# A change to a kernel

A Trainium2 kernel in raw Bass for eight cores. Each change is traced through the code before it is run; then its result is given, and at the end why.

## The inputs

From the reference program:

~~~python
D_MODEL = 1024
BATCH = 8
SEQ = 2048
DEPTH = 2
A_DILATION_PAIRS = ((128, 1), (512, 4), (2048, 16))
A_GROUPS = len(A_DILATION_PAIRS)
A_HEADS = 4
A_HEAD_DIM = 128
A_QK_WIDTH = A_GROUPS * A_HEADS * A_HEAD_DIM
A_OUT_WIDTH = A_HEADS * A_HEAD_DIM
A_BLOCK = 128
ROPE_THETA = 10000.0
NEG_INF = -1e30
B_WIDTH = 512
B_KERNEL = 31
C_WIDTH = D_MODEL
C_KERNEL = 3
FFN_HIDDEN = -(-8 * D_MODEL // (3 * 256)) * 256
PLE_DIM = 256
N_EVEN = (DEPTH + 1) // 2
N_ODD = DEPTH // 2
DN_ALPHA = float((2 * DEPTH) ** 0.25)
DN_BETA = float((8 * DEPTH) ** -0.25)
LN_EPS = 1e-5
EVEN_IN_WIDTH = 3 * A_QK_WIDTH + 2 * B_WIDTH
EVEN_OUT_WIDTH = A_OUT_WIDTH + B_WIDTH
kernel_name = "hybrid_dilated_attn_conformer_shortconv_deepnorm"
def setup_inputs(seed: int = 0) -> dict:
    key = jax.random.key(seed)
    ks = jax.random.split(key, 19)
    d = D_MODEL
    def nrm(k, shape, scale):
        return jax.random.normal(k, shape, jnp.float32) * scale
    return {
        "x": nrm(ks[0], (BATCH, SEQ, d), 1.0),
        "p": nrm(ks[1], (DEPTH, BATCH, SEQ, PLE_DIM), 1.0),
        "even_w_in": nrm(ks[2], (N_EVEN, d, EVEN_IN_WIDTH), d ** -0.5),
        "even_w_out": nrm(ks[3], (N_EVEN, EVEN_OUT_WIDTH, d), EVEN_OUT_WIDTH ** -0.5 * DN_BETA),
        "conf_conv_w": nrm(ks[4], (N_EVEN, B_KERNEL, B_WIDTH), B_KERNEL ** -0.5),
        "conf_conv_b": nrm(ks[5], (N_EVEN, B_WIDTH), 0.02),
        "conf_ln_g": 1.0 + nrm(ks[6], (N_EVEN, B_WIDTH), 0.02),
        "conf_ln_b": nrm(ks[7], (N_EVEN, B_WIDTH), 0.02),
        "odd_w_in": nrm(ks[8], (N_ODD, d, 3 * C_WIDTH), d ** -0.5),
        "odd_conv_w": nrm(ks[9], (N_ODD, C_KERNEL, C_WIDTH), C_KERNEL ** -0.5),
        "odd_w_out": nrm(ks[10], (N_ODD, C_WIDTH, d), C_WIDTH ** -0.5 * DN_BETA),
        "ln_mix_g": 1.0 + nrm(ks[11], (DEPTH, d), 0.02),
        "ln_mix_b": nrm(ks[12], (DEPTH, d), 0.02),
        "ln_ffn_g": 1.0 + nrm(ks[13], (DEPTH, d), 0.02),
        "ln_ffn_b": nrm(ks[14], (DEPTH, d), 0.02),
        "ffn_w_in": nrm(ks[15], (DEPTH, d, 2 * FFN_HIDDEN), d ** -0.5),
        "ffn_w_out": nrm(ks[16], (DEPTH, FFN_HIDDEN, d), FFN_HIDDEN ** -0.5 * DN_BETA),
        "ple_w_proj": nrm(ks[17], (DEPTH, PLE_DIM, d), PLE_DIM ** -0.5),
        "ple_w_gate": nrm(ks[18], (DEPTH, d, d), d ** -0.5),
    }
~~~

## The kernel

This version passes the check below. Parts that the changes do not touch are left out, as marked.

~~~python
import numpy as np
import concourse.bass as bass
import concourse.mybir as mybir
from concourse.bass_utils import run_bass_kernel_spmd
F32 = mybir.dt.float32
BF16 = mybir.dt.bfloat16
AF = mybir.ActivationFunctionType
ALU = mybir.AluOpType
T = 2048
D = 1024
NT = 16
FF = 2816
# ... lines 13 to 17 left out
K = 1024
BASE = 16512
R_A = BASE
R_B = R_A + 64 * K
R_C = R_B + 32 * K
R_C_SZ = 50 * K
R_W1 = R_C + R_C_SZ
RING = R_W1 + 16 * K
MISC = RING + 16 * K
# ... lines 27 to 72 left out
ms28 ms29 cast1 xt0 ms30 mb13 ms31 mb14 xt1 sq6 cast2 xt2 sq7 cast3 sq8 mb15 sq9 xt3 sq10 cast4 xt4 cast5 cast6 si0
# ... lines 74 to 109 left out
def listed(text):
    out = []
    for word in text.split():
        kind = word.rstrip("0123456789.")
        numbers = tuple(int(n) for n in word[len(kind):].split("."))
        out.append((kind, numbers if len(numbers) > 1 else numbers[0]))
# ... lines 116 to 118 left out
def build():
# ... lines 120 to 122 left out
    x_d = din("x", [T, D])
# ... lines 124 to 127 left out
    ewout_d = din("even_w_out", [128, 8, D])
# ... lines 129 to 135 left out
    owout_d = din("odd_w_out", [128, 8, D])
    lmg_d = din("ln_mix_g", [2, D])
    lmb_d = din("ln_mix_b", [2, D])
    lfg_d = din("ln_ffn_g", [2, D])
    lfb_d = din("ln_ffn_b", [2, D])
    fwin_d = din("ffn_w_in", [2, NF, 128, 8, 256])
    fwout_d = din("ffn_w_out", [2, 128, NF, D])
    pwp_d = din("ple_w_proj", [2, 128, 2, D])
    pwg_d = din("ple_w_gate", [2, 128, 8, D])
    rope_d = din("rope", [4, 64, 2, 512])
    out_d = nc.dram_tensor("out", [T, D], F32, kind="ExternalOutput").ap()
    scr = [nc.dram_tensor("scr%d" % hp, [T, 3 - hp, 256], F32, kind="Internal").ap() for hp in range(2)]
    xs = nc.dram_tensor("xs", [32, 128, D], BF16, kind="Internal").ap()
    scs = [nc.dram_tensor("scs%d" % hp, [2, T, 4], F32, kind="Internal").ap() for hp in range(2)]
    def sb(name, shape, dt, off):
        return nc.alloc_sbuf_tensor_at(name, list(shape), dt, offset=off)
    def sb2(name, shape, dt, off, step):
        return [sb("%s%d" % (name, i), shape, dt, off + i * step) for i in range(2)]
    x_tok = sb("x_tok", [128, NT, D], F32, R_A)
# ... lines 155 to 161 left out
    xf = [sb("xf0", [128, 8, 512], F32, R_A + 40 * K), sb("xf1", [128, 8, 512], F32, R_C + 16640)]
    wf = [sb("wf0", [128, 8, 256], F32, R_A + 56 * K), sb("wf1", [128, 8, 256], F32, R_C + 16640 + 16 * K)]
    Wglu = sb("Wglu", [128, 8, 1024], BF16, R_C)
    Zt = sb("Zt", [128, 64, 130], BF16, R_C)
    WmixE = sb("WmixE", [128, 8, D], BF16, R_C)
    Z = sb("Z", [128, 64, 16, 8], BF16, R_C + 16640)
    Zn = sb("Zn", [128, 16, 512], BF16, R_C)
    attnT = sb("attnT", [128, 4, T], BF16, R_C + 16640)
    th = sb("th", [128, 1024], F32, R_C + 16640 + 8 * K)
    yh = sb("yh", [128, 1024], F32, R_C + 16640 + 12 * K)
    L0 = sb2("La", [128, 3, 256], F32, R_C + 16640 + 8 * K, 3 * K)
    L0a = sb("La2", [128, 2, 256], F32, R_C + 16640 + 14 * K)
    Wt = sb2("Wt", [128, 8, 3, 128], BF16, R_C + 16640 + 16 * K, 6 * K)
    base = sb("base", [128, 384], BF16, R_C + 16640 + 28 * K)
    convT = sb("convT", [128, 4, T], BF16, R_C + 16640 + 16 * K)
    off_tail = R_C + 16640 + 32 * K
# ... lines 178 to 184 left out
    hTf = sb("hTf", [128, 4, T], BF16, R_C)
    hTq = sb("hTq", [128, 6, 512], BF16, R_C)
    ringx = sb2("ringx", [128, 8, 256], BF16, R_C + 8 * K, 4 * K)
    Wpg = sb("Wpg", [128, 8, D], BF16, R_C + 16 * K)
    Wpp = sb("Wpp", [128, 2, D], BF16, R_C + 32 * K)
    lnp2 = sb("lnp2", [128, 2, D], F32, R_C + 36 * K)
    sigt1 = sb("sigt1", [128, D], F32, R_C + 44 * K)
    yT = sb("yT", [128, 8, T], BF16, R_C)
    ub = sb2("ub", [128, 2 + T], F32, R_C + 32 * K, 8224)
    ube = [sb("ube0", [128, 2 + T], F32, R_W1 + 4 * K), sb("ube1", [128, 2 + T], F32, R_C + 8 * K - 32)]
    Wmix = sb("Wmix", [128, 8, D], BF16, R_W1)
    Wfo = sb2("Wfo", [128, 4, D], BF16, R_W1, 8 * K)
    ring = [sb("ring%d" % i, [128, 8, 256], BF16, RING + i * 4 * K) for i in range(4)]
    wqkv = ring + sb2("wx", [128, 8, 256], BF16, R_A + 32 * K, 4 * K)
    cursor = [MISC]
    def misc(name, shape, dt):
        n = int(np.prod(shape[1:])) * (4 if dt == F32 else 2)
        t_ = sb(name, shape, dt, cursor[0])
        cursor[0] += (n + 31) // 32 * 32
        return t_
    ident = misc("ident", [128, 128], BF16)
    identf = misc("identf", [128, 128], F32)
    dlt = misc("dlt", [128, 8], BF16)
    maskf = misc("maskf", [128, 256], F32)
    clg = misc("clg", [128, 4], F32)
    clb = misc("clb", [128, 4], F32)
    ocw = misc("ocw", [128, 8, 3], F32)
    off_dg0 = cursor[0]
    sgt = [misc("sgt%d" % i, [128, 512], F32) for i in range(2)]
    ctmp = [misc("ctmp%d" % i, [128, 512], F32) for i in range(2)]
    off_dg1 = cursor[0]
# ... lines 216 to 221 stand in the diff
    ccbB = sb("ccbB", [128, 512], F32, off_dg1)
    ext = sb2("ext", [128, 8, 256], BF16, off_dg1, 4 * K)
    L0b = sb("La3", [128, 256], F32, off_dg1)
# ... lines 225 to 231 stand in the diff
    L1 = [sb("Lb%d" % i, [128, 4, 2, 256], F32, R_A + o * K) for i, o in enumerate((8, 16, 40, 48))]
    cst = sb("cst", [128, 16, 6], F32, cursor[0] + 4 * K + 512)
# ... lines 234 to 239 stand in the diff
    mhalf, warm = mhalf2[:, 0:1], mhalf2[:, 1:2]
    ST = misc("ST", [128, 6, 16, 4], F32)
    assert cursor[0] <= 229376, cursor[0]
    PD = [nc.alloc_psum_tensor("pd%d" % i, [128, 1024], F32) for i in range(3)]
    PTB = [nc.alloc_psum_tensor("ptb%d" % i, [128, 1024], BF16) for i in range(2)]
    def half(i):
        return PD[i // 2][:, (i % 2) * 512:(i % 2) * 512 + 512]
    sem = nc.alloc_semaphore
    pool_const, dve_const, d_prm = sem("pool_const"), sem("dve_const"), sem("d_prm")
    d_ring = [sem("d_ring%d" % i) for i in range(4)]
    d_x = [sem("d_x%d" % i) for i in range(8)]
    d_xf = [[sem("d_xf%d%d" % (b, i)) for i in range(4)] for b in range(2)]
    d_wf, act_cx, dve_cw = [sem("d_wf%d" % i) for i in range(6)], sem("act_cx"), sem("dve_cw")
    d_rope = [(sem("d_rope0"), 32), (sem("d_rope1"), 16), (d_wf[0], 32), (d_wf[1], 32)]
    act_rc = sem("act_rc")
# ... lines 255 to 270 left out
    d_wmix, d_lnp1, d_lnp1b, d_lnp2 = sem("d_wmix"), sem("d_lnp1"), sem("d_lnp1b"), sem("d_lnp2")
# ... lines 272 to 274 left out
    act_cast1, pe_tr1, act_xT1 = sem("act_cast1"), sem("pe_tr1"), sem("act_xT1")
    d_wfo = [sem("d_wfo%d" % i) for i in range(2)]
    d_rx = [sem("d_rx%d" % i) for i in range(2)]
    d_ple = sem("d_ple")
    pe_fi, act_silu, dve_h = sem("pe_fi"), sem("act_silu"), sem("dve_h")
    pe_fo, dve_acc, dve_bn2, dve_mv2 = sem("pe_fo"), sem("dve_acc"), sem("dve_bn2"), sem("dve_mv2")
    pool_rs2, dve_xg2, dve_aff2, dve_x3 = sem("pool_rs2"), sem("dve_xg2"), sem("dve_aff2"), sem("dve_x3")
    act_cast2, dve_x2T = sem("act_cast2"), sem("dve_x2T")
    d_xs, d_xb = ([sem("d_%s%d" % (n, i)) for i in range(2)] for n in ("xs", "xb"))
    d_p = [sem("d_p%d" % i) for i in range(2)]
    pe_gate, act_sig, pe_proj, dve_sig = sem("pe_gate"), sem("act_sig"), sem("pe_proj"), sem("dve_sig")
    act_cast3, pe_tr3, act_xT3 = sem("act_cast3"), sem("pe_tr3"), sem("act_xT3")
    d_out = [sem("d_out%d" % i) for i in range(4)]
    dve_ub0, pe_ob, pe_oc, pe_oh = sem("dve_ub0"), sem("pe_ob"), sem("pe_oc"), sem("pe_oh")
    d_ext = [sem("d_ext%d" % i) for i in range(2)]
# ... lines 290 to 295 stand in the diff
    PE_ORDER, ACT_ORDER, DVE_ORDER, POOL_ORDER, SP_ORDER = orders()
    LEAD = [(u % 4, u // 4) for u in range(16)]
    AMID = {8: 0, 10: 1, 12: 2, 14: 3}
    def end_units(s):
        n = s - NT + 4
        return [n] if NT <= s < NT + 4 else []
    def layer_order(l):
        if l == 0:
            out = [{"oc": ("mo", v, 0)}.get(k) or ("in",) + LEAD[v] for k, v in PE_ORDER if k in ("oc", "in")]
        else:
            out = []
            for s in range(NT + 8):
                if s < NT:
                    out.append(("mo", s, 0))
                    if s in AMID:
                        out.append(("in",) + LEAD[AMID[s]])
                out += [("in",) + LEAD[n] for n in end_units(s)]
                if s >= 3 and s - 3 < NT:
                    out.append(("tr1", s - 3, 0))
            out += [("in",) + LEAD[n] for n in range(8, 16)]
        for pi in range(4):
            if pi:
                out += [("in", f, tc) for f in range(*FG[pi]) for tc in range(4)]
            out += [("out", pi, t) for t in range(NT)]
        for c in range(5):
            q = c - 1
            if c < 4:
                for f in range(*FG[4]):
                    out.append(("in", f, c))
                    if q >= 0 and f >= 18:
                        out.append(("tr2", 4 * q + f - 18, 0))
                    if l == 0 and c >= 2 and f in (16, 20, 21):
                        out.append(("tr3", 4 * (q - 1) + {16: 1, 20: 2, 21: 3}[f], 0))
# ... lines 329 to 336 stand in the diff
                t = 4 * q + i
                if l == 1 and t == NT - 1:
# ... lines 339 to 353 stand in the diff
    TURNS = [[u for u in o if u[0][:2] != "tr"] for o in ORDER]
    SCORED = sum(k == "oc" or k == "in" for k, v in PE_ORDER[:PE_ORDER.index(("s", 47))])
    def pairs_of(turns, late, first):
        pairs, held = {}, [(first + i) % 3 for i in range(3)]
        for i, u in enumerate(turns):
            p = next(p for p in held if p != 2 or i >= late)
            held.remove(p)
            held.append(p)
            pairs[u] = p
        return pairs
    PAIR = [pairs_of(TURNS[0], SCORED, 0)]
    PAIR.append(pairs_of(TURNS[1], 0, (PAIR[0]["odb", 0, 3] + 72) % 3))
    FORMER = [{u: next((w for w in t[:i][::-1] if PAIR[l][w] == PAIR[l][u]), None) for i, u in enumerate(t)} for l, t in
              enumerate(TURNS)]
    ODD0 = PAIR[0]["odb", 0, 3]
# ... lines 369 to 371 left out
    def freed(l, u):
# ... lines 373 to 376 left out
            return dve_h, 88 * l + IN_NO[a, b] + 1
        if kind == "out":
            return dve_acc, 80 * l + 16 * a + b + 1
        if kind == "gate":
            return act_sig, 16 * l + a + 1
        if kind == "proj":
            return dve_sig, 16 * l + a + 1
        return (dve_u if kind == "od" else dve_y), OD_NO[a, b] + 1
    def odd_half(n, w):
        return half((2 * ODD0 + 3 * (n - 8) + w) % 6)
    def hidden_tile(l, f, tc):
        i = LEAD.index((f, tc)) if f < 4 else 16
        if i < 4:
            return pT[i // 2][:, i % 2, :]
        if l == 0 and i < 8:
# ... lines 392 to 397 stand in the diff
        if 20 <= k < 28:
            return pe_ob, 32 if k == 27 else 24 if k >= 24 else 16 if k == 23 else 8
        l = int(k >= 28)
        return pe_fi, 88 * l + max(IN_NO[k - FK[l], tc] for tc in range(4)) + 1
    def h_done(l, pi, tc):
        return 88 * l + max(IN_NO[f, tc] for f in range(*FG[pi])) + 1
    BANK0 = [u for u in PE_ORDER if u[0] in ("z", "cb", "mb", "t")]
    BEFORE = dict(zip(BANK0[1:], BANK0))
    def rows_of(m):
        hp, t = divmod(m, 16)
        if hp:
            return [Uk[t // 2][:, t % 2, :], L1[t // 4][:, t % 4, 0, :], L1[t // 4][:, t % 4, 1, :]], d_l1[t // 4], 16
        if t % 3 == 2:
            return [L0a[:, 0, :], L0a[:, 1, :], L0b[:]], d_l0[2], 32 * (t // 3 + 1)
        return [L0[t % 3][:, g, :] for g in range(3)], d_l0[t % 3], 16 * (t // 3 + 1)
# ... lines 413 to 431 left out
    def tensor_program(pe):
# ... lines 433 to 687 left out
        def odd_back(t):
# ... lines 689 to 693 left out
            transpose_tile(castd[t % 2], 1, 8).then_inc(pe_tr3, 1)
# ... lines 695 to 742 left out
        def layer_tail(l):
# ... lines 744 to 746 left out
            for kind, a, b in ORDER[l][32 * (1 - l):]:
# ... lines 748 to 751 left out
                elif kind == "tr2":
                    continue
                elif kind == "tr3":
                    odd_back(a)
                elif kind == "mo":
                    t = a
                    if t % 4 == 0:
                        pe.wait_ge(dve_y, 29 + t // 4)
                    if t < 3:
                        pe.wait_ge(dve_u, (31, 32, 32)[t])
                        pe.wait_ge(dve_y, (29, 31, 32)[t])
# ... lines 763 to 770 left out
                elif kind == "out":
# ... lines 772 to 780 left out
                    elif t % 4 == 0:
                        pe.wait_ge(dve_h, h_done(l, pi, t // 4))
                    turns = [(hf, ff) for hf in range(2) for ff in range(nf)]
                    if fresh:
                        turns = [(hf, ff) for hf in range(2) for ff in range(5)] + [(0, 5), (1, 5)]
                    for hf, ff in turns:
                        if fresh and (hf, ff) == (0, 5):
                            pe.wait_ge(dve_h, h_done(l, pi, t // 4))
                        ht = hidden_tile(l, FG[pi][0] + ff, t // 4)[:, t % 4 * 128:(t % 4 + 1) * 128]
                        wo = Wfo[pi % 2][:, ff, :] if pi < 4 else Wfo[ff // 4][:, ff % 4, :]
                        mm = pe.matmul(bank[:, hf * 512:(hf + 1) * 512], lhsT=ht, rhs=wo[:, hf * 512:(hf + 1) * 512],
                                       start=(ff == 0), stop=(ff == nf - 1))
                    mm.then_inc(pe_fo, 1)
                elif kind == "gate":
                    t = a
# ... lines 796 to 802 stand in the diff
                                           rhs=Wpg[:, c, hf * 512:(hf + 1) * 512], start=(c == 0), stop=(c == 7))
                        if l == 1 and t == NT - 1:
                            mm.then_inc(pe_gate, 1)
                    if l == 0 or t < NT - 1:
                        mm.then_inc(pe_gate, 1)
                elif kind == "proj":
                    t = a
                    q = t // 4
                    pe.wait_ge(d_p[q % 2], 16 * (2 * l + q // 2 + 1))
                    for hf in range(2):
                        for c in range(2):
                            mm = pe.matmul(bank[:, hf * 512:(hf + 1) * 512],
                                           lhsT=pT[q % 2][:, c, (t % 4) * 128:(t % 4 + 1) * 128],
                                           rhs=Wpp[:, c, hf * 512:(hf + 1) * 512], start=(c == 0), stop=(c == 1))
                    mm.then_inc(pe_proj, 1)
                elif kind == "od":
# ... lines 819 to 823 left out
                elif kind == "odb":
                    j, tc = a, b
                    odd_third(2, OD_NO[j, tc], j, tc, bank[:, 0:512]).then_inc(pe_ob, 1)
        def short_conv_rest():
            for n in range(8, 32):
                j, tc = divmod(n, 4)
                if n == 8:
                    pe.wait_ge(dve_y, 7)
# ... lines 832 to 834 left out
                if n == 9:
                    pe.wait_ge(dve_y, 8)
# ... lines 837 to 839 left out
                else:
                    pe.wait_ge(dve_y, max(n - 1, 8))
                odd_third(2, n, j, tc, odd_half(n, 2)).then_inc(pe_ob, 1)
# ... lines 843 to 852 left out
    def scalar_program(act):
# ... lines 854 to 954 left out
        def even_mixer():
# ... lines 956 to 963 left out
            for kind, v in ACT_ORDER:
# ... lines 965 to 998 left out
                elif kind == "xt":
# ... lines 1000 to 1008 left out
        def squares(l, t):
# ... lines 1010 to 1013 left out
            act.activation(out=xT[:, :, t * 128:(t + 1) * 128], in_=x_tok[:, t, :].rearrange("p (c n) -> p c n", c=8),
                           func=AF.Square, bias=mv[:, t, 3:4], accum_out=mv[:, t, 1:2]).then_inc(act_ln1, 1)
        def cast1(l, t):
# ... lines 1017 to 1020 left out
            elif l:
                act.wait_ge(dve_x2T, 15 + t)
# ... lines 1023 to 1027 left out
        def xT3_move(t):
            act.wait_ge(pe_tr3, t + 1)
            act.activation(out=xT[:, :, t * 128:(t + 1) * 128], in_=PTB[1][:].rearrange("p (c n) -> p c n", c=8),
                           func=AF.Copy).then_inc(act_xT3, 1)
# ... lines 1032 to 1042 left out
        def cast2(l, t):
            n, dst = 16 * l + t, gate_tile(l, t)
            act.wait_ge(dve_aff2, n + 1)
            if l == 0 and t >= 12:
                act.wait_ge(dve_x2T, t - 1)
            elif t >= 4:
                act.wait_ge(dve_x2T, n - 3)
            elif t < 2:
                act.wait_ge(pe_tr1, 16 * l + 15 + t)
            else:
                act.wait_ge(dve_aff1, 16 * l + 16)
            act.activation(out=dst[:], in_=x_tok[:, t, :], func=AF.Copy).then_inc(act_cast2, 1)
            act.wait_ge(act_cast2, n + 1)
            if n >= 2:
                act.wait_ge(d_xs[t % 2], 16 * (n // 2))
            act.dma_start(out=xs[n], in_=dst[:]).then_inc(d_xs[t % 2], 16)
        def cast3(t):
            act.wait_ge(dve_x3, t + 1)
            if t >= 2:
                act.wait_ge(pe_tr3, t - 1)
# ... lines 1063 to 1068 left out
        def sigmoid(l, t):
            act.wait_ge(pe_gate, 16 * l + t + 1)
            if t >= 2:
                act.wait_ge(dve_x3, 16 * l + t - 1)
            if l == 1 and t == NT - 1:
                for hf in range(2):
                    act.wait_ge(pe_gate, 32 + hf)
# ... lines 1076 to 1080 left out
        def odd_early(j2, tc):
            odd_copy(OD_NO[j2, tc], PD[PAIR[0]["od", j2, tc]][:, 0:512])
        def embedding(l):
            for c in range(5):
                q = c - 1
                if c < 4:
                    for f in range(*FG[4]):
                        if l == 0 and q >= 1:
                            if f in (18, 19):
                                cast3(4 * (q - 1) + f - 16)
                            if f in (16, 17):
                                xT3_move(4 * (q - 1) + f - 16)
                        silu(l, f, c)
                        if q >= 0 and 17 <= f < 21:
                            cast2(l, 4 * q + f - 17)
                        if l == 0 and q >= 1 and f >= 20:
# ... lines 1097 to 1130 stand in the diff
        even_mixer()
        for l in range(2):
            if l == 1:
                for s in range(NT + 8):
                    norm_slot(s)
                for n in range(8, 16):
                    silu(1, *LEAD[n])
            for kind, a, b in MAIN:
                if kind == "in":
                    silu(l, a, b)
            embedding(l)
            if l == 0:
                for n in range(8, 32):
                    odd_copy(n, odd_half(n, 0))
    def vector_program(dve):
        def rope(n, i, part):
# ... lines 1147 to 1156 left out
            dve.tensor_tensor(out=rt1[:, part, :], in0=bank, in1=rcs[:, 0, cs], op=ALU.mult)
            if part == 0:
                dve.tensor_tensor(out=rt2[:, 1, :], in0=bank, in1=rcs[:, 1, cs], op=ALU.mult).then_inc(dve_rope, 1)
            else:
                dve.scalar_tensor_tensor(out=rt2[:, 0, :], in0=bank, scalar=-1.0, in1=rcs[:, 1, cs], op0=ALU.mult,
                                         op1=ALU.mult).then_inc(dve_rope, 1)
        def masked(a):
# ... lines 1164 to 1173 left out
            for hs, n, bs, m in parts:
                d = dve.scalar_tensor_tensor(out=sS[a % 2][:, hs, 0:m], in0=sc[:, hs, 0:m], scalar=-SCALE,
                                             in1=maskf[:, 256 - m:256].unsqueeze(1).broadcast_to([128, n, m]),
                                             op0=ALU.mult, op1=ALU.add)
# ... lines 1178 to 1184 left out
        def merge_weights(batch):
# ... lines 1186 to 1198 left out
            dve.tensor_tensor(out=MW[:, sl, 1:3, :], in0=mmin[:, sl].unsqueeze(2).broadcast_to(two), in1=STL[:, sl, :, 2:4],
                              op=ALU.subtract).then_inc(dve_md, 1)
        def merge_sums(batch):
# ... lines 1202 to 1208 left out
            dve.tensor_tensor(out=mden[:, sl, 0, :], in0=MW[:, sl, 0, :], in1=src[0][:, :, 0:2], op=ALU.mult)
            dve.tensor_tensor(out=mden[:, sl, 1:3, :], in0=MW[:, sl, 1:3, :], in1=STL[:, sl, :, 0:2], op=ALU.mult).then_inc(dve_mk, 1)
# ... lines 1211 to 1216 left out
            dve.tensor_tensor(out=MW[:, sl], in0=MW[:, sl], in1=msum[:, sl].unsqueeze(2).broadcast_to([128, t1 - t0, 3, 2]),
                              op=ALU.mult).then_inc(dve_mw, 1)
        def merge(m):
# ... lines 1220 to 1224 left out
            for h in range(2):
                acc = L[0][:, h * 128:(h + 1) * 128]
                d = dve.scalar_tensor_tensor(out=acc, in0=L[1][:, h * 128:(h + 1) * 128], scalar=MW[:, t, 1, h:h + 1], in1=acc,
                                             op0=ALU.mult, op1=ALU.add)
# ... lines 1229 to 1232 left out
            for h in range(2):
                d = dve.scalar_tensor_tensor(out=ao[m % 4][:, h * 128:(h + 1) * 128], in0=L[2][:, h * 128:(h + 1) * 128],
                                             scalar=MW[:, t, 2, h:h + 1], in1=L[0][:, h * 128:(h + 1) * 128],
                                             op0=ALU.mult, op1=ALU.add)
            d.then_inc(dve_mg, 1)
        def gated(b):
            dve.wait_ge(act_glu, b + 1)
            dve.scalar_tensor_tensor(out=Z[:, :, b, :], in0=sgg[b % 2][:].rearrange("p (g c) -> p g c", c=8), scalar=1.0,
                                     in1=PD[b % 2][:, 0:512].rearrange("p (g c) -> p g c", c=8), op0=ALU.add,
                                     op1=ALU.mult).then_inc(dve_glu, 1)
# ... lines 1243 to 1246 left out
        def conv_move(c):
            dve.wait_ge(pe_conv, c + 1)
            sl = slice(64 * c, 64 * c + 64)
            dve.tensor_tensor(out=Z[:, 8 * c:8 * c + 8],
                              in0=PD[2][:].rearrange("p (g a c) -> p g a c", g=8, a=16),
                              in1=ccbB[:, sl].rearrange("p (g c) -> p g c", g=8).unsqueeze(2).broadcast_to([128, 8, 16, 8]),
                              op=ALU.add).then_inc(dve_yc, 1)
        def conv_statistics(i):
# ... lines 1255 to 1259 left out
            for a in range(4 * i, 4 * i + 4):
                dve.bn_aggr(out=mv[:, a, 0:2], in_=cst[:, a, :]).then_inc(dve_cmv, 1)
        def conv_norm(i):
            if i == 0:
                dve.wait_ge(pool_crs, 2)
            for a in range(4 * i, 4 * i + 4):
                dve.tensor_scalar(out=Zn[:, a, :].rearrange("p (g c) -> p g c", c=8), in0=Z[:, :, a, :], scalar1=mv[:, a, 2:3],
                                  scalar2=mv[:, a, 3:4], op0=ALU.mult, op1=ALU.add).then_inc(dve_cz, 1)
        def conv_product(b):
            ah, j = BACK[b]
            dve.wait_ge(act_cs, b + 1)
            dve.scalar_tensor_tensor(out=convT[:, j, :].rearrange("p (u a) -> p u a", a=16)[:, :, 8 * ah:8 * ah + 8],
                                     in0=th[:].rearrange("p (u a) -> p u a", a=8), scalar=1.0,
                                     in1=yh[:].rearrange("p (u a) -> p u a", a=8), op0=ALU.add, op1=ALU.mult).then_inc(dve_cp, 1)
# ... lines 1274 to 1336 left out
                    affine1(0, v)
                elif kind == "hi":
                    hidden(0, *LEAD[v])
        def statistics(t, ready, n):
            dve.wait_ge(ready, n)
            st = stt[t % 2]
            dve.bn_stats(out=st[:, 0, :], in_=x_tok[:, t, 0:512])
            return dve.bn_stats(out=st[:, 1, :], in_=x_tok[:, t, 512:1024])
        def affine1(l, t):
            n, xt = 16 * l + t, x_tok[:, t, :]
            if t == 0:
                dve.wait_ge(d_lnp1, 16 * (l + 1))
                dve.wait_ge(d_lnp1b, 16 * (l + 1))
            dve.wait_ge(act_ln1, n + 1)
            dve.scalar_tensor_tensor(out=xt, in0=xt, scalar=mv[:, t, 3:4], in1=lnp1g[l][:], op0=ALU.add,
# ... lines 1352 to 1358 stand in the diff
            dve.wait_ge(dve_mv2, 16 * l + t + 1)
            dve.scalar_tensor_tensor(out=xt, in0=xt, scalar=mv[:, t, 0:1], in1=lnp2[:, 0, :], op0=ALU.subtract,
                                     op1=ALU.mult).then_inc(dve_xg2, 1)
        def shift2(l, t):
            xt = x_tok[:, t, :]
            dve.wait_ge(pool_rs2, 16 * l + t + 1)
            dve.wait_ge(dve_xg2, 16 * l + t + 1)
            dve.scalar_tensor_tensor(out=xt, in0=xt, scalar=mv[:, t, 2:3], in1=lnp2[:, 1, :], op0=ALU.mult,
                                     op1=ALU.add).then_inc(dve_aff2, 1)
        def hidden(l, f, tc):
            n = 88 * l + IN_NO[f, tc]
            pi = next(i for i, (f0, f1) in enumerate(FG) if f0 <= f < f1)
            dve.wait_ge(act_silu, n + 1)
            ht = hidden_tile(l, f, tc)
            if pi == 4 and f == 16:
                dve.wait_ge(pe_fo, 80 * l + 64 + 4 * tc)
            elif pi > 0 and f == FG[pi][0]:
                dve.wait_ge(pe_fo, 80 * l + 16 * (pi - 1) + 4 * tc + 4)
# ... lines 1377 to 1380 left out
            dve.tensor_tensor(out=ht, in0=PD[PAIR[l]["in", f, tc]][:, 512:1024], in1=sgt[n % 2][:],
                              op=ALU.mult).then_inc(dve_h, 1)
        def accumulate(l, pi, t):
            n = 80 * l + 16 * pi + t
            xt = x_tok[:, t, :]
            bank = PD[PAIR[l]["out", pi, t]]
            dve.wait_ge(pe_fo, n + 1)
            if pi == 0:
                dve.wait_ge(dve_aff1, 16 * l + t + 1)
                dve.wait_ge(act_cast1, 16 * l + t + 1)
                dve.scalar_tensor_tensor(out=xt, in0=xt, scalar=ALPHA, in1=bank[:], op0=ALU.mult,
                                         op1=ALU.add).then_inc(dve_acc, 1)
            else:
                dve.wait_ge(dve_acc, n - 15)
                dve.tensor_tensor(out=xt, in0=xt, in1=bank[:], op=ALU.add).then_inc(dve_acc, 1)
        def residual(l, t):
            n = 16 * l + t
            xt = x_tok[:, t, :]
# ... lines 1399 to 1401 left out
            dve.scalar_tensor_tensor(out=xt, in0=xt, scalar=ALPHA, in1=PD[PAIR[l]["mo", t, 0]][:], op0=ALU.mult, op1=ALU.add,
                                     accum_out=mv[:, t, 0:1]).then_inc(dve_res, 1)
            dve.wait_ge(dve_res, n + 1)
            dve.tensor_scalar_mul(out=mv[:, t, 3:4], in0=mv[:, t, 0:1], scalar1=-1.0 / D).then_inc(dve_mv1, 1)
# ... lines 1406 to 1414 left out
        def sig_mult(l, t):
            n = 16 * l + t
            dve.wait_ge(pe_proj, n + 1)
            parts = [slice(0, 512), slice(512, D)] if n == 31 else [slice(0, D)]
            for k, sl in enumerate(parts):
                dve.wait_ge(act_sig, n + 1 + k)
                dve.tensor_tensor(out=sigt[t % 2][:, sl], in0=PD[PAIR[l]["proj", t, 0]][:, sl], in1=sigt[t % 2][:, sl],
                                  op=ALU.mult).then_inc(dve_sig, 1)
                dve.wait_ge(dve_sig, n + 1 + k)
                dve.tensor_tensor(out=x_tok[:, t, sl], in0=x_tok[:, t, sl], in1=sigt[t % 2][:, sl],
                                  op=ALU.add).then_inc(dve_x3, 1)
        def odd_unit(n, j, tc, bank_h, bank_b):
# ... lines 1427 to 1429 left out
            dve.wait_ge(act_oc, n + 1)
            dve.tensor_tensor(out=u[:, 2 + a:514 + a], in0=bank_h, in1=sgt[n % 2][:], op=ALU.mult).then_inc(dve_u, 1)
            dve.wait_ge(dve_u, n + 1)
            dve.tensor_scalar_mul(out=ct[:], in0=u[:, 2 + a:514 + a], scalar1=ocw[:, j, 2:3]).then_inc(dve_ct, 1)
            dve.wait_ge(dve_ct, 3 * n + 1)
            dve.scalar_tensor_tensor(out=ct[:], in0=u[:, 1 + a:513 + a], scalar=ocw[:, j, 1:2], in1=ct[:],
                                     op0=ALU.mult, op1=ALU.add).then_inc(dve_ct, 1)
            dve.wait_ge(dve_ct, 3 * n + 2)
            dve.scalar_tensor_tensor(out=ct[:], in0=u[:, a:512 + a], scalar=ocw[:, j, 0:1], in1=ct[:],
                                     op0=ALU.mult, op1=ALU.add).then_inc(dve_ct, 1)
            dve.wait_ge(dve_ct, 3 * n + 3)
            dve.wait_ge(pe_ob, n + 1)
            dve.tensor_tensor(out=yT[:, j, tc * 512:(tc + 1) * 512], in0=bank_b, in1=ct[:], op=ALU.mult).then_inc(dve_y, 1)
        def odd_early(j2, tc):
            odd_unit(OD_NO[j2, tc], j2, tc, PD[PAIR[0]["od", j2, tc]][:, 512:1024], PD[PAIR[0]["odb", j2, tc]][:, 0:512])
# ... lines 1445 to 1455 stand in the diff
            dve.wait_ge(d_lnp2, 32 * (l + 1))
            for c in range(5):
                q = c - 1
                if c < 4:
                    for f in range(*FG[4]):
                        hidden(l, f, c)
                        if q >= 0 and f < 20:
                            shift2(l, 4 * q + f - 16)
                        if q >= 0 and f >= 20:
                            turn(l, 4 * q + f - 20)
                    for i in range(4):
                        a = 4 * c + i
                        accumulate(l, 4, a)
# ... lines 1469 to 1474 stand in the diff
                    for i in range(2):
                        dve.memset(ube[i][:, 0:2], 0.0).then_inc(dve_ub0, 1)
                    dve.wait_ge(dve_ub0, 2)
                    odd_early(0, 0)
                    turn(0, 12)
                    odd_early(1, 0)
                    turn(0, 13)
# ... lines 1482 to 1489 stand in the diff
                    if 0 < c < 4:
                        if i < 2:
                            gain2(l, 4 * c + i + 2)
                    if c == 3:
                        shift2(l, 4 * c + i)
            if l == 0:
                odd_early(0, 2)
                odd_early(1, 2)
                odd_early(0, 3)
                odd_early(1, 3)
        even_mixer()
        for l in range(2):
            if l == 1:
                for s in range(NT + 8):
                    norm_slot(s)
# ... lines 1505 to 1507 left out
                if kind == "in":
                    hidden(l, a, b)
                else:
                    accumulate(l, a, b)
            embedding(l)
            if l == 0:
                dve.wait_ge(dve_x3, 16)
                for i in range(2):
                    dve.memset(ub[i][:, 0:2], 0.0).then_inc(dve_ub0, 1)
                dve.wait_ge(dve_ub0, 4)
                for n in range(8, 32):
                    odd_unit(n, n // 4, n % 4, odd_half(n, 1), odd_half(n, 2))
    def gpsimd_program(pool):
        def load_piece(k):
            if k >= 4:
# ... lines 1523 to 1528 stand in the diff
        def load_unit(n, w):
            if n == 1:
                for i in range(2, 4):
                    pool.wait_ge(d_xf[1][i], 48)
            else:
                pool.wait_ge(pe_q, 16 * (n - 1))
                pool.wait_ge(pe_v, 8 * (n - 1))
            pool.dma_start(out=wqkv[3 * (n % 2) + w][:], in_=ewin_d[n, w]).then_inc((d_wq, d_wk, d_wv)[w][n % 2], 16)
        def load_wt(c):
            if c == 0:
                pool.wait_ge(dve_cw, 7)
                pool.wait_ge(act_cw, 1)
            if c >= 2:
                pool.wait_ge(pe_conv, c - 1)
# ... lines 1543 to 1547 left out
        def expand(c, h):
# ... lines 1549 to 1552 left out
            pool.tensor_tensor(out=Wt[1][:, 4 * h:4 * h + 4].rearrange("p g s (a c) -> p (g s a) c", c=8),
                               in0=base[:, 192 * h:192 * h + 192].unsqueeze(2).broadcast_to([128, 192, 8]),
                               in1=dlt[:].unsqueeze(1).broadcast_to([128, 192, 8]), op=ALU.mult).then_inc(pool_wt, 1)
# ... lines 1556 to 1562 left out
        def scales(tiles, ready, value, eps, done, n):
            r, m, k = mv[:, tiles, 2], mv[:, tiles, 3], tiles.stop - tiles.start
            pool.wait_ge(ready, value)
            pool.tensor_scalar(out=r, in0=mv[:, tiles, 1], scalar1=eps, scalar2=None, op0=ALU.add)
            pool.tensor_scalar(out=m, in0=mv[:, tiles, 0], scalar1=-1.0, scalar2=None, op0=ALU.mult).then_inc(pool_ve, 1)
            pool.wait_ge(pool_ve, len(scaled) + 1)
            scaled.append(n)
            pool.tensor_tensor(out=r, in0=r, in1=mhalf[:].broadcast_to([128, k]), op=ALU.pow).then_inc(done, 1)
            pool.wait_ge(done, 2 * n + 1)
            pool.tensor_tensor(out=m, in0=m, in1=r, op=ALU.mult).then_inc(done, 1)
# ... lines 1573 to 1585 left out
        def load_wmix():
            pool.wait_ge(pe_proj, 16)
            pool.wait_ge(dve_y, 8)
            pool.dma_start(out=Wmix[:], in_=owout_d).then_inc(d_wmix, 16)
        def load_wfo(l, pi):
# ... lines 1591 to 1593 left out
            else:
                pool.wait_ge(pe_fo, 80 * l + 16 * (pi - 1))
# ... lines 1596 to 1598 left out
        def load_last(l):
            pool.wait_ge(pe_fo, 80 * l + 64)
# ... lines 1601 to 1607 left out
        def load_ext(o):
            e = (o - 4) % 3
            if o < 6:
                pool.wait_ge(pe_gate, 16)
            else:
                pool.wait_ge(pe_ob, 16)
            pool.dma_start(out=ext[e][:], in_=owin_d[o]).then_inc(d_ext[e], 16)
        def scale1(l, t):
            r = mv[:, t, 2:3]
            pool.wait_ge(act_ln1, 16 * l + t + 1)
            pool.tensor_scalar(out=r, in0=mv[:, t, 1:2], scalar1=1.0 / D, scalar2=EPS, op0=ALU.mult,
                               op1=ALU.add).then_inc(pool_ve, 1)
            pool.wait_ge(pool_ve, len(scaled) + 1)
            scaled.append(t)
            pool.tensor_tensor(out=r, in0=r, in1=mhalf[:], op=ALU.pow).then_inc(pool_rs1, 1)
        def scale2(l, t):
            r = mv[:, t, 2:3]
            pool.wait_ge(dve_mv2, 16 * l + t + 1)
            pool.tensor_scalar(out=r, in0=mv[:, t, 1:2], scalar1=EPS, scalar2=None, op0=ALU.add).then_inc(pool_ve, 1)
            pool.wait_ge(pool_ve, len(scaled) + 1)
            scaled.append(t)
# ... lines 1629 to 1691 left out
    def sync_program(sp):
# ... lines 1693 to 1717 left out
        sp.dma_start(out=ccbB[:], in_=ccb_d.broadcast_to([128, 512])).then_inc(d_prm, 16)
# ... lines 1719 to 1785 left out
        def store(t):
            sp.wait_ge(dve_x3, 16 + t + 1)
            if t >= 4:
                sp.wait_ge(d_out[t % 4], 16 * (t // 4))
            sp.dma_start(out=out_d[t * 128:(t + 1) * 128, :], in_=x_tok[:, t, :]).then_inc(d_out[t % 4], 16)
        for kind, v in SP_ORDER:
            if kind == "su":
                store_u(v)
            elif kind == "ls":
                load_statistics(v)
            elif kind == "ll":
                load_rows(v)
            elif kind == "lx":
                load_x(v)
            elif kind == "lp":
                if v == 0:
                    for i in range(2):
                        sp.wait_ge(d_u[i], 32 * len(range(i, 40, 3)))
# ... lines 1804 to 1815 stand in the diff
                    sp.dma_start(out=lnp2[:, 0, :], in_=lfg_d[l:l + 1, :].broadcast_to([128, D])).then_inc(d_lnp2, 16)
                    sp.dma_start(out=lnp2[:, 1, :], in_=lfb_d[l:l + 1, :].broadcast_to([128, D])).then_inc(d_lnp2, 16)
                elif kind == "tr2":
                    back(l, a)
                elif kind == "proj" and l == 1 and a >= 2:
                    store(a - 2)
        store(14)
        for hf in range(2):
            sl = slice(hf * 512, (hf + 1) * 512)
            sp.wait_ge(dve_x3, 32 + hf)
            sp.dma_start(out=out_d[1920:2048, sl], in_=x_tok[:, 15, sl]).then_inc(d_out[3], 16)
        for i in range(4):
            sp.wait_ge(d_out[i], 80 if i == 3 else 64)
    with nc.Block() as block:
        block.tensor(tensor_program)
# ... lines 1831 to 1852 left out
def _even_columns(w):
    qk = w[:, :3072].reshape(D, 2, 6, 2, 2, 64).transpose(0, 1, 2, 4, 3, 5).reshape(D, 3072)
# ... lines 1855 to 1865 left out
def make_in_maps(inputs):
# ... lines 1867 to 1870 left out
    fw = f(inputs["ffn_w_in"]).reshape(2, D, 2, NF, 128).transpose(0, 1, 3, 2, 4).reshape(2, D, 2 * FF)
# ... lines 1872 to 1897 left out
    for b in range(8):
# ... lines 1899 to 1902 left out
        maps.append(m)
# ... lines 1904 to 1912 left out
~~~

## The check

Each version is built for the chip and then run in the instruction-level simulator with its race detector on. The run must end, and the outputs must be finite and agree with the reference within bounds. A version can fail by a data race, a semaphore race, a deadlock, NaN or inf, wrong values, a read of memory that it has not written, or a refusal by the build. The simulator fills memory that was never written with NaN and refuses most reads of bytes that still belong to an earlier tile. The race detector takes semaphore waits and drains, with what follows from them, as order. Queue order serves between TensorE's matmuls and transposes, except in the row-tile case below; on another engine it does not order a compute instruction's write after an earlier compute instruction's read, whatever the distance. It also counts as data races, when nothing orders them, two engines on one PSUM bank and 32-partition quadrant, reads included; two matmuls from different row tiles of one tiling mode into one bank and quadrant; and two Pool instructions in which different Q7 cores both read or both write the same 16 partitions, the cores being counted from each operand's start partition. A wait on an engine's compute instruction covers its earlier compute instructions. Most reads of SBUF or PSUM bytes last written under another tensor's name are refused, padding included.

## Change 1, to the kernel above

~~~diff
--- before.py
+++ after.py
@@ -216,6 +216,7 @@
     castt = [misc("castt%d" % i, [128, D], BF16) for i in range(2)]
     castg = castt + [sb("castg%d" % i, [128, D], BF16, off_dg0 + (4 + 2 * i) * K) for i in range(2)]
     x2T = [misc("x2T%d" % i, [128, 8, 128], BF16) for i in range(2)]
+    x2Tc = sb("x2Tc", [128, 8, 128], BF16, R_C + 6 * K)
     dlt32 = sb("dlt32", [128, 8], F32, off_dg0)
     Pb = sb2("Pb", [128, 1024], BF16, off_dg0, 2 * K)
     sS = [sb("sS0", [128, 4, 256], F32, off_dg0 + 4 * K), sb("sS1", [128, 4, 256], F32, off_dg1 + 4 * K)]
@@ -225,7 +226,7 @@
     pT = [misc("pT%d" % i, [128, 2, 512], BF16) for i in range(2)]
     PTt = sb2("PTt", [128, 1024], BF16, cursor[0] - 4 * K, 2 * K)
     lnp1g = [sb("lnp1g0", [128, D], F32, cursor[0]), sb("lnp1g1", [128, D], F32, off_dg1 + 4 * K)]
-    lnp1b = sb("lnp1b", [128, D], F32, off_dg0 + 4 * K)
+    lnp1b = [sb("lnp1b0", [128, D], F32, off_dg0 + 4 * K), sb("lnp1b1", [128, D], F32, cursor[0])]
     Ust = sb2("Ust", [128, 2, 256], F32, cursor[0], 2 * K) + [sb("Ust2", [128, 2, 256], F32, off_dg1 + 2 * K)]
     ao = [ao0] + [sb("ao%d" % i, [128, 256], BF16, cursor[0] + 4 * K + (0, 992, 1504)[i - 1]) for i in (1, 2, 3)]
     wfk = [sb("wfk%d" % i, [128, 4, 256], F32, o + 4 * K) for i, o in enumerate((off_dg0, off_dg1))]
@@ -234,6 +235,7 @@
     mden = sb("mden", [128, NT, 3, 2], F32, cursor[0] + 4 * K + 512)
     sigt = [misc("sigt0", [128, D], F32), sigt1]
     castd = [sb("castd0", [128, D], BF16, R_C + 48 * K), misc("castd1", [128, D], BF16)]
+    x2Td = [sb("x2Td0", [128, 8, 128], BF16, R_C + 48 * K), sb("x2Td1", [128, 8, 128], BF16, cursor[0] - 2 * K)]
     stt = [misc("stt%d" % i, [128, 2, 6], F32) for i in range(2)]
     mv = misc("mv", [128, NT, 4], F32)
     mhalf2 = misc("mhalf", [128, 2], F32)
@@ -290,6 +292,7 @@
     act_oc, dve_u, dve_ct, dve_y = sem("act_oc"), sem("dve_u"), sem("dve_ct"), sem("dve_y")
     pieces = [fwin_d[0][f] for f in range(NF - 2)]
     ODD_RING = {0: 20, 1: 21, 2: 22, 3: 23, 6: 24, 7: 25, 8: 26, 9: 27}
+    ODD_AT = len(pieces)
     pieces += [owin_d[o] for o in ODD_RING] + [fwin_d[1][f] for f in range(NF - 2)]
     FK = (0, 28)
     landed = [16 * (k // 4 + 1) for k in range(len(pieces))]
@@ -329,8 +332,8 @@
                 for i in range(4):
                     out.append(("out", 4, 4 * c + i))
             elif l == 0:
-                out += [("tr3", 9, 0), ("od", 0, 0), ("odb", 0, 0), ("tr3", 10, 0), ("tr2", 12, 0), ("od", 1, 0), ("odb", 1, 0),
-                        ("tr3", 11, 0), ("tr2", 13, 0)]
+                out += [("od", 0, 0), ("odb", 0, 0), ("tr3", 9, 0), ("tr2", 12, 0), ("od", 1, 0), ("odb", 1, 0),
+                        ("tr3", 10, 0), ("tr2", 13, 0)]
             if q < 0:
                 continue
             for i in range(4):
@@ -339,15 +342,19 @@
                     out += [("proj", t, 0), ("gate", t, 0)]
                     continue
                 out.append(("gate", t, 0))
-                if c == 4 and i < 2 or l == 1 and c == 3 and i >= 2:
+                if l == 0 and c == 4 and i < 2:
                     out.append(("tr2", t + 2, 0))
+                if l == 1 and c == 3:
+                    out.append(("tr2", t + 4, 0))
                 out.append(("proj", t, 0))
                 if l == 0 and i == 3:
                     out.append(("tr3", 4 * q, 0))
                 if l == 0 and c == 4 and i < 2:
                     out += [("od", i, 1), ("odb", i, 1)]
+                    if i == 0:
+                        out.append(("tr3", 11, 0))
         if l == 0:
-            out += [("od", 0, 2), ("odb", 0, 2), ("tr3", 13, 0), ("od", 1, 2), ("odb", 1, 2), ("tr3", 14, 0), ("tr3", 15, 0),
+            out += [("od", 0, 2), ("tr3", 13, 0), ("odb", 0, 2), ("tr3", 14, 0), ("od", 1, 2), ("tr3", 15, 0), ("odb", 1, 2),
                     ("od", 0, 3), ("odb", 0, 3), ("od", 1, 3), ("odb", 1, 3)]
         return out
     ORDER = [layer_order(0), layer_order(1)]
@@ -392,6 +399,10 @@
             return x2T[i // 2 - 2][:, 4 * (i % 2):4 * (i % 2) + 4, :].rearrange("p c n -> p (c n)")
         pi = next(i for i, (f0, f1) in enumerate(FG) if f0 <= f < f1)
         return hTf[:, f - FG[pi][0], tc * 512:(tc + 1) * 512] if pi < 4 else hTq[:, f - 16, :]
+    def turned_tile(l, t):
+        if l:
+            return (x2T + x2Td)[t % 4]
+        return (x2T + [x2Tc])[t % 3] if t < 12 else x2T[t % 2]
     def gate_tile(l, t):
         return castg[t % 2 if l == 0 and t >= 12 else t % 4]
     def piece_used(k):
@@ -796,7 +807,7 @@
                     if t == 0:
                         pe.wait_ge(d_ple, 32 * (l + 1))
                     pe.wait_ge(dve_x2T, o + t + 1)
-                    pairs = x2T[t % 2][:].rearrange("p c n -> p (c n)").rearrange("p (c n w) -> p c n w", c=4, w=2)
+                    pairs = turned_tile(l, t)[:].rearrange("p c n -> p (c n)").rearrange("p (c n w) -> p c n w", c=4, w=2)
                     for hf in range(2):
                         for c in range(8):
                             mm = pe.matmul(bank[:, hf * 512:(hf + 1) * 512], lhsT=pairs[:, c // 2, :, c % 2],
@@ -1097,34 +1108,36 @@
                             xT3_move(4 * (q - 1) + f - 18)
                 elif l == 0:
                     xT3_move(8)
-                    xT3_move(9)
+                    cast2(l, 12)
                     cast3(10)
                     odd_early(0, 0)
+                    cast2(l, 13)
+                    xT3_move(9)
                     cast3(11)
-                    cast2(l, 12)
+                    odd_early(1, 0)
                     xT3_move(10)
-                    odd_early(1, 0)
-                    cast2(l, 13)
-                    xT3_move(11)
                 for i in range(4):
                     t = 4 * q + i
                     if q >= 0:
-                        ahead = c == 4 and i < 2 or l == 1 and c == 3 and i >= 2
-                        if ahead:
+                        if l == 0 and c == 4 and i < 2:
                             cast2(l, t + 2)
                         sigmoid(l, t)
+                        if l == 1 and c == 3:
+                            cast2(l, t + 4)
                         if l == 0 and i >= 2:
                             cast3(t - 2)
                         if l == 0 and c == 4 and i < 2:
                             odd_early(i, 1)
+                            if i == 0:
+                                xT3_move(11)
             if l == 0:
                 xT3_move(12)
                 cast3(14)
                 odd_early(0, 2)
                 xT3_move(13)
                 cast3(15)
+                xT3_move(14)
                 odd_early(1, 2)
-                xT3_move(14)
                 xT3_move(15)
                 odd_early(0, 3)
                 odd_early(1, 3)
@@ -1352,7 +1365,7 @@
                                      op1=ALU.mult).then_inc(dve_xg1, 1)
             dve.wait_ge(pool_rs1, n + 1)
             dve.wait_ge(dve_xg1, n + 1)
-            dve.scalar_tensor_tensor(out=xt, in0=xt, scalar=mv[:, t, 2:3], in1=lnp1b[:], op0=ALU.mult,
+            dve.scalar_tensor_tensor(out=xt, in0=xt, scalar=mv[:, t, 2:3], in1=lnp1b[l][:], op0=ALU.mult,
                                      op1=ALU.add).then_inc(dve_aff1, 1)
         def gain2(l, t):
             xt = x_tok[:, t, :]
@@ -1445,11 +1458,15 @@
         def turn(l, t):
             n = 16 * l + t
             dve.wait_ge(d_xb[t % 2], 64 * (n // 2 + 1))
-            if n >= 2:
-                dve.wait_ge(pe_gate, n - 1)
-            else:
-                dve.wait_ge(pe_fo, 16)
-            dve.transpose(out=x2T[t % 2][:].bitcast(F32).rearrange("p c n -> p (c n)").rearrange("p (c a i) -> p a c i", c=4, a=4),
+            if l:
+                dve.wait_ge(pe_gate, max(n - 3, 16))
+                if t < 4:
+                    dve.wait_ge(pe_tr3, 16)
+            elif t < 3:
+                dve.wait_ge(pe_fo, 64)
+            else:
+                dve.wait_ge(pe_gate, t - 2 if t < 14 else t - 1)
+            dve.transpose(out=turned_tile(l, t)[:].bitcast(F32).rearrange("p c n -> p (c n)").rearrange("p (c a i) -> p a c i", c=4, a=4),
                           in_=gate_tile(l, t)[:].bitcast(F32).rearrange("p (a c j) -> p a c j", a=4, c=4)).then_inc(dve_x2T, 1)
         def embedding(l):
             o = 16 * l
@@ -1469,6 +1486,10 @@
                         statistics(a, dve_acc, 80 * l + 64 + a + 1).then_inc(dve_bn2, 1)
                         dve.wait_ge(dve_bn2, o + a + 1)
                         dve.bn_aggr(out=mv[:, a, 0:2], in_=stt[a % 2][:]).then_inc(dve_mv2, 1)
+                    if q >= 0:
+                        turn(l, 4 * q + 2)
+                        if l == 1:
+                            turn(l, 4 * q + 3)
                     for i in range(4 if c == 0 else 2):
                         gain2(l, 4 * c + i)
                 elif l == 0:
@@ -1482,8 +1503,10 @@
                 for i in range(4):
                     t = 4 * q + i
                     if q >= 0:
+                        if l == 0 and c < 4 and i == 0:
+                            turn(l, t + 3)
                         sig_mult(l, t)
-                        if i < 2 or l == 1 and c == 3:
+                        if c == 4 and i < 2 or l == 1 and c == 3 and i >= 2:
                             turn(l, t + 2)
                         if l == 0 and c == 4 and i < 2:
                             odd_early(i, 1)
@@ -1523,6 +1546,8 @@
                 s, v = piece_used(k - 4)
                 pool.wait_ge(s, v)
                 pool.wait_ge(d_ring[k % 4], landed[k - 4])
+                if k == ODD_AT:
+                    pool.wait_ge(dve_x2T, 10)
             else:
                 pool.wait_ge(pe_q, 96)
             pool.dma_start(out=ring[k % 4][:], in_=pieces[k]).then_inc(d_ring[k % 4], 16)
@@ -1804,12 +1829,13 @@
                     sp.dma_start(out=lnp1g[0][:], in_=lmg_d[0:1, :].broadcast_to([128, D])).then_inc(d_lnp1, 16)
                 else:
                     sp.wait_ge(act_exp, 188)
-                    sp.dma_start(out=lnp1b[:], in_=lmb_d[0:1, :].broadcast_to([128, D])).then_inc(d_lnp1b, 16)
+                    sp.dma_start(out=lnp1b[0][:], in_=lmb_d[0:1, :].broadcast_to([128, D])).then_inc(d_lnp1b, 16)
         for l in range(2):
             if l == 1:
-                sp.wait_ge(dve_y, 32)
+                sp.wait_ge(dve_x3, 16)
+                sp.dma_start(out=lnp1b[1][:], in_=lmb_d[1:2, :].broadcast_to([128, D])).then_inc(d_lnp1b, 16)
+                sp.wait_ge(pe_ob, 32)
                 sp.dma_start(out=lnp1g[1][:], in_=lmg_d[1:2, :].broadcast_to([128, D])).then_inc(d_lnp1, 16)
-                sp.dma_start(out=lnp1b[:], in_=lmb_d[1:2, :].broadcast_to([128, D])).then_inc(d_lnp1b, 16)
             for kind, a, b in ORDER[l][32 * (1 - l):]:
                 if (kind, a, b) == ("out", 0, 0):
                     sp.wait_ge(pe_mo, 16 * (l + 1))
~~~

### Trace

1. Hunks in order.
- `x2Tc`: 2048 B at R_C+6K.
- `lnp1b` becomes a list: `lnp1b0` at off_dg0+4K, `lnp1b1` at `cursor[0]`.
- `x2Td0` at R_C+48K, `x2Td1` at `cursor[0] - 2 * K`.
- `ODD_AT` = 20.
- `layer_order`: tr3 and tr2 moved in layer 0 (c==4 and the tail); layer 1 emits tr2 12..15 at c==3.
- `turned_tile`, and the gate's `lhsT` through it.
- ACT: cast2, cast3, xT3_move and odd_early reordered.
- `affine1` reads `lnp1b[l]`.
- `turn`: new waits and output. The DVE embedding issues turns earlier.
- Pool: piece 20 waits `dve_x2T` 10.
- SP: `lnp1b1` loads after `dve_x3` 16, `lnp1g1` after `pe_ob` 32.

2. `x2Tc` bytes. `hTq` is 6*512*2 = 6144 B, so it ends at R_C+6K, and `ringx` starts at R_C+8K. `hTf` (16K) covers the bytes. The first use is t=2, and `elif t < 3: dve.wait_ge(pe_fo, 64)` follows every output matmul of passes 0..3, so `hTf` reads are finished. `ube1` starts at R_C+8160, 32 B inside `x2Tc`. Does its memset race gate 11, the last reader (t=2,5,8,11)? Before the memset DVE ran sig_mult(11), which waits `act_sig` 12; sigmoid(11) waited `pe_gate` 12. Ordered. `yT[1]` at 6K..8K is written in odd_early(1,2) and (1,3), later still.

3. Layer 0 ring. t<12 uses t%3; t=12..15 use x2T[t%2].
- t=3 (x2T0) waits `pe_gate` 1: gate 0.
- t=7 waits 5: gate 4.
- t=11 (`x2Tc`) waits 9: gate 8.
- t=12 (x2T0, last held tile 9) waits 10: gate 9.
- t=13 (x2T1, tile 10) waits 11: gate 10.
- t=14 waits 13 and t=15 waits 14: gates 12 and 13.

Every overwrite has its reader's completion. The early hidden tiles in x2T were read in pass 0, inside `pe_fo` 64.

4. Layer 1 ring. t=0..3 wait `max(n-3,16)` = 16 and `pe_tr3` 16. t=4 has n=20 and waits 17, gate(1,0). t=15 has n=31 and waits 28, gate(1,11). `x2Td0` lies on `castd0` and `x2Td1` on `castd1`, whose readers are the tr3 transposes, all covered by `pe_tr3` 16. `ub1` runs from R_C+40992 to R_C+49192, 40 B into `x2Td0` (R_C+49152). Its last reads are DVE steps with `dve_ct` increments, and `dve.wait_ge(dve_ct, 3 * n + 3)` orders them. `sigt1` ends at R_C+48K exactly.

5. `lnp1b1`. No `misc` allocation stands between `pT` and `sigt0`, so it has exactly `sigt0`'s 4K. The load waits `dve_x3` 16, after every layer 0 sig_mult read. The next ACT write is sigmoid(1,0), which waits `pe_gate` 17; gate(1,0) waits `dve_x2T` 17; DVE's affine1 reads precede that turn. That wait covers them.

6. `lnp1g1` at off_dg1+4K. `castt` takes off_dg1..+4K and x2T takes +4K..+8K; ext[1] has the same bytes. Does dropping `dve_y` 32 lose a DVE user? `ctmp` lies at off_dg0+4K, where `lnp1b` sat before; nothing read by the odd units on DVE lies under `lnp1g1`. The gates and the ext[1] readers are PE work, and `pe_ob` 32 is the last B third. Some of `short_conv_rest` is left out; the release of ring piece 27 by the same value agrees with B being last. In layer 1, turn(1,0) overwrites `lnp1g1` after its readers, since affine1 waits `dve_xg1`.

7. Turn order on DVE must be ascending. Layer 0: f=20,21 give 4q,4q+1; after the accumulates 4q+2; at i==0 4q+3; then at c==4 12,13,14,15. Layer 1: 4q..4q+3 for q<3, then 12,13 at c==3 with i=2,3, then 14,15. Each value appears once.
Does turn(0,3) before sig_mult(0) lock? It waits gate 0, which needs turn 0 and a pair freed by an accumulate, both earlier on DVE.

8. Pairs. `TURNS` removes all "tr" units, and the remaining sequence is unchanged, so `PAIR` and `FORMER` are the same.

9. Layer 0, c==4, PE against ACT.
- tr3 9 uses cast3(9) and xT3(8).
- tr3 10, after odb(1,0), uses cast3(11)'s predecessor cast3(10) and xT3(9). ACT reaches xT3(9) after odd_early(0,0), and od(0,0) precedes tr3 9 on PE: no cycle.
- tr3 11 follows odb(0,1). ACT reaches xT3(11) after odd_early(0,1), and cast3(11) was earlier.
- cast3(12) waits `pe_tr3` 11, tr3 10. cast3(13) waits 12, tr3 11. Both are on PE before tr3 12.
- Tail: od(0,2), tr3 13 (cast3 13, xT3 12), odb(0,2), tr3 14 (cast3 14, xT3 13), od(1,2), tr3 15 (cast3 15, xT3 14). ACT runs xT3(14) before odd_early(1,2), and tr3 14 precedes od(1,2). xT3(15) comes after.

Tile 11 is moved before od(0,2), which reads columns of tiles 8..11, and tile 15 before od(0,3). The transpose numbers stay 0..15 in order.

10. Layer 1, c==3. DVE: sig8, gain14, shift12; sig9, gain15, shift13; sig10, turn12, shift14; sig11, turn13, shift15. ACT: sigmoid8, cast12; sigmoid9, cast13; sigmoid10, cast14; sigmoid11, cast15. Does cast14 hold sigmoid11? It needs shift14, behind turn12, which needs back(12) from cast12 and gate 8. All are earlier. SP: back12, store6, back13, store7, back14, store8, back15; store8 waits sig_mult(8), already passed. cast2(12) reuses castg[0] after `dve_x2T` 25, turn 8. The chain ends.

11. Pool's wait at k=20 is on turn 9. `piece_used(16)` already needs in(16,3). Turn 9 is at c=3, f=21 on DVE; f=20,21 come through `ringx`, not piece 20. It needs scale2(9) issued earlier on Pool; that order is left out and cannot be settled. Pool can do the scaling of c==2 before this piece is even permitted, so no printed line forces a cycle. The body of `back` is left out too; cast2 in the diff still precedes each back.

12. Weighing. No fault follows from the printed lines. The riskiest new access is the `x2Tc`/`ube1` overlap, closed by sig_mult(11)'s `act_sig` wait; next is `x2Td` on `castd`, closed by `pe_tr3` 16. The residual risk is Pool's unseen order around piece 20. The forecast is a pass.

Verdict before the run: it passes the check (chance of passing: 82 in 100).

### Result

The version passed the check. It also gave the right result on a Trainium2 chip.

## Why change 1 passed

A near version failed with a data race:

~~~text
RaceCondition: Single-core race (core 0)
WRITE(lnp1g1_142) without proper synchronization with prior op WRITE(ext1_135) that updates d_ext1 to 16, but this WRITE only waited on d_ext1 >= 0. Both are SDMA packets (numbered per (queue, engine) ring, over the whole run, in the order their producers registered them): prior is packets on SWDGE queue 0 (qPoolDynamic) engines 0,1,2,3,4,5,6,7,8,9,10,11,12,13,14,15 (#66 on engine 0); current is packets on HWDGE queue of SP (qSPDynamicHW) engines 0,1,2,3,4,5,6,7,8,9,10,11,12,13,14,15 (#230 on engine 0): different DMA queues, and nothing but a waited semaphore orders packets across queues. Reme [cut]
[cut]
~~~

From that version to this one:

~~~diff
--- before.py
+++ after.py
@@ -1834,6 +1834,7 @@
             if l == 1:
                 sp.wait_ge(dve_x3, 16)
+                sp.dma_start(out=lnp1b[1][:], in_=lmb_d[1:2, :].broadcast_to([128, D])).then_inc(d_lnp1b, 16)
+                sp.wait_ge(pe_ob, 32)
                 sp.dma_start(out=lnp1g[1][:], in_=lmg_d[1:2, :].broadcast_to([128, D])).then_inc(d_lnp1, 16)
-                sp.dma_start(out=lnp1b[1][:], in_=lmb_d[1:2, :].broadcast_to([128, D])).then_inc(d_lnp1b, 16)
             for kind, a, b in ORDER[l][32 * (1 - l):]:
                 if (kind, a, b) == ("out", 0, 0):
~~~

The easiest place to break is the early refill of the layer 1 norm parameters on SP. `lnp1g1` lies at `off_dg1 + 4 * K`, the bytes of `ext[1]` from `sb2("ext", ..., off_dg1, 4 * K)`. Pool fills `ext[1]` in `load_ext(5)` after `pe_gate` 16 and, by the same formula, in `load_ext(11)` after `pe_ob` 16. The change drops `sp.wait_ge(dve_y, 32)`. Its substitute `sp.wait_ge(dve_x3, 16)` only says that the last layer 0 embedding tile is added. It says nothing about the `ext[1]` loads or the PE reads of them.

The near version issued `lnp1g1` straight after that wait. The message names this pair: the write of `lnp1g1` against the write of `ext1` that takes `d_ext1` to 16, with only `d_ext1 >= 0` waited on. This version puts `sp.wait_ge(pe_ob, 32)` before the load. The value 32 is the last odd third matmul group. PE must have consumed the `ext[1]` weights by then, after waiting for them; that PE wait is left out.

`lnp1b1` may go earlier because it shares bytes with `sigt0`, whose layer 0 reads `dve_x3` 16 covers. The rule is in the message and in the Trainium skill on DMA: only a waited semaphore orders transfers of different queues.

The trace in hindsight. The forecast was right. Step 6 decided it: it puts `lnp1g1` and `ext[1]` on the same bytes and closes them with `pe_ob` 32. Step 5 separates `lnp1b1`, which needs only `dve_x3` 16. The last step named the `x2Tc`/`ube1` overlap as riskiest, while the near run broke at the `lnp1g1` load. 

Step 6 rested on the left-out parts of `short_conv_rest` and on PE's unseen `d_ext` waits. Step 10 rested on the left-out body of `back`, and step 11 on Pool's left-out order. The result settles these doubts: the wait on `dve_x2T` 10 at piece 20 closes no cycle, and the run ends with right values, in the simulator and on a chip.

To carry over. When a parameter load is moved earlier behind a weaker wait, list every tensor placed on its destination bytes, DMA-filled ones included, and check that the new wait covers both their fills and their last reads. Split loads that share one wait if their destinations become free at different times.
